# Two transformer layers with MLA, sparse attention, S5, mLSTM and PEER

A Trainium2 kernel in Tile, and a series of changes to it. Each change is traced through the code, then its result is given.

The residual `x` stays in SBUF while `mix1`, `peer`, `mix2` and a second `peer` add to it, each working on normalised, transposed activations `hh` and `hl`. Weights stream in through `weights`, are split into a high and a low part, and `mm3` accumulates three products per block in PSUM. Side work is written as Python generators in `K.bg`; `K.step(n)` visits them in turn, each `yield` charges its value against the credit, and an overshoot is carried into the next call. In `mix2` the lane `s5` runs 34 rounds over 32 blocks and then a short tail, next to the lanes `gates` and `heads`, while the main code projects and convolves. Tile derives the waits between conflicting accesses from the order in which they are traced, so the place at which a lane's code is traced decides what it reads and its rank within each tag.

## The inputs

The reference program's inputs, by name, type and shape:

~~~text
x: float32 [1, 256, 2048]
positions: int32 [1, 256]
norm_mix_g: float32 [1, 2048]
w_in: float32 [1, 2048, 7568]
mla_q_norm_g: float32 [1, 512]
mla_kv_norm_g: float32 [1, 256]
mla_w_uq: float32 [1, 512, 8, 192]
mla_w_uk: float32 [1, 256, 8, 128]
mla_w_uv: float32 [1, 256, 8, 128]
w_branch_a: float32 [1, 1024, 2048]
w_branch_b: float32 [1, 1024, 2048]
w_out: float32 [1, 2048, 2048]
norm_ffn_g: float32 [1, 2048]
peer_w_q: float32 [1, 2048, 8, 128]
peer_sub_keys: float32 [1, 8, 2, 128, 64]
peer_u: float32 [1, 16384, 2048]
peer_v: float32 [1, 16384, 2048]
norm_final_g: float32 [2048]
norm1_g_2: float32 [1, 2048]
w_in_2: float32 [1, 2048, 5128]
b_gates_2: float32 [1, 8]
conv_qk_w_2: float32 [1, 4, 2048]
mlstm_norm_g_2: float32 [1, 1024]
s5_lambda_re_2: float32 [1, 64, 64]
s5_lambda_im_2: float32 [1, 64, 64]
s5_log_dt_2: float32 [1, 64]
s5_b_re_2: float32 [1, 64, 64, 16]
s5_b_im_2: float32 [1, 64, 64, 16]
s5_c_re_2: float32 [1, 64, 16, 64]
s5_c_im_2: float32 [1, 64, 16, 64]
s5_d_2: float32 [1, 64, 16]
s5_glu_w_2: float32 [1, 64, 16, 32]
w_out_2: float32 [1, 2048, 2048]
norm2_g_2: float32 [1, 2048]
peer_wq_2: float32 [1, 2048, 2048]
peer_subkeys_2: float32 [1, 2, 128, 128]
peer_u_2: float32 [1, 16384, 2048]
peer_v_2: float32 [1, 16384, 2048]
final_g_2: float32 [2048]
~~~

## The kernel

This version passes the check below. Parts that the changes do not touch are left out, as marked.

~~~python
from contextlib import ExitStack
import numpy as np
import concourse.bass as bass
import concourse.tile as tile
from concourse import mybir
dt = mybir.dt
F32, F32R, F16, U32, I32 = dt.float32, dt.float32r, dt.float16, dt.uint32, dt.int32
AF = mybir.ActivationFunctionType
OP = mybir.AluOpType
AX = mybir.AxisListType
P = 128
T = 256
TB = 2
D = 2048
KD = D // P
EPS = 1e-6
LOW = -3.0e38
class Ctx:
    def __init__(self, ctx, tc):
        self.tc, self.nc = tc, tc.nc
        nc = self.nc
        pool = lambda name, bufs, **kw: ctx.enter_context(tc.tile_pool(name=name, bufs=bufs, **kw))
# ... lines 23 to 26 left out
        it = self.const.tile([P, P], F32, name="iota_f")
        nc.gpsimd.iota(it, pattern=[[1, P]], base=0, channel_multiplier=-1,
                       allow_small_or_imprecise_dtypes=True)
        self.diff = it
        self.ident = self.const.tile([P, P], F32, name="ident")
        nc.vector.tensor_scalar(self.ident, it, 0.0, None, op0=OP.is_equal)
        self.iota = self.const.tile([P, P], F16, name="iota_h")
        nc.gpsimd.iota(self.iota, pattern=[[1, P]], base=0, channel_multiplier=0,
                       allow_small_or_imprecise_dtypes=True)
        self.half_pi = self.const.tile([P, 1], F32, name="half_pi")
        nc.vector.memset(self.half_pi, float(np.pi / 2))
        self.x = self.state.tile([P, TB, D], F32, name="x")
        self.sq = self.state.tile([P, TB, 4], F32, name="x_sq")
        self.bg = []
        self.late = []
        self.credit = 0.0
    def defer(self, fn):
        self.late.append(fn)
    def flush(self):
        late, self.late = self.late, []
        for fn in late:
            fn()
    def load_x(self, src):
        for c in range(4):
            for tb in range(TB):
                cc = slice(c * 512, (c + 1) * 512)
                self.nc.sync.dma_start(self.x[:, tb, cc], src[tb * P:(tb + 1) * P, cc])
                self.square(tb, c)
    def square(self, tb, c):
        junk = self.ps.tile([P, 512], F32, name="ps_u", bufs=2)
        self.nc.scalar.activation(junk, self.x[:, tb, c * 512:(c + 1) * 512], AF.Square,
                                  accum_out=self.sq[:, tb, c:c + 1])
    def add_x(self, tb, c, ps, last=True):
        xx = self.x[:, tb, c * 512:(c + 1) * 512]
        self.nc.vector.tensor_tensor(xx, xx, ps, op=OP.add)
        if last:
            self.square(tb, c)
    def rstd_x(self):
        ss = self.wp.tile([P, TB], F32, name="ss", bufs=2)
        self.nc.vector.tensor_reduce(ss, self.sq, AX.X, OP.add)
        return self.rsqrt(ss, 1.0 / D, TB)
    def step(self, n):
        self.credit = min(self.credit, 0.0) + n
        idle = 0
        while self.credit > 0 and idle < len(self.bg):
            lane = self.bg.pop(0)
            try:
                took = next(lane)
            except StopIteration:
                continue
            self.bg.append(lane)
            self.credit -= took
            idle = 0 if took else idle + 1
    def lane(self):
        chain = []
        def run():
            while True:
                while not chain:
                    yield 0
                x = chain.pop(0)
                if x is None:
                    return
                yield from x
        self.bg.append(run())
        return chain
    def drain(self):
        while self.bg:
            self.credit = 0.0
            self.step(1)
    def weights(self, src, n=D, pool=0):
        nc = self.nc
        raw = self.wp.tile([P, D], F32, name="w_raw", bufs=2)
        nc.sync.dma_start(raw[:, :n], src)
        hi = self.wp.tile([P, D], F32R, name="w_hi", bufs=2)
        lo = self.wp.tile([P, D], F32R, name="w_lo", bufs=2)
        nc.scalar.copy(hi[:, :n], raw[:, :n])
        if pool:
            nc.gpsimd.tensor_tensor(lo[:, n - pool:n], raw[:, n - pool:n], hi[:, n - pool:n].bitcast(F32), op=OP.subtract)
        m = n - pool
        nc.vector.tensor_tensor(lo[:, :m], raw[:, :m], hi[:, :m].bitcast(F32), op=OP.subtract)
        return hi, lo
    def mm3(self, out, ah, al, bh, bl, start, stop):
        mm = self.nc.tensor.matmul
        mm(out, lhsT=ah, rhs=bh, start=start, stop=False)
        mm(out, lhsT=ah, rhs=bl, start=False, stop=False)
        mm(out, lhsT=al, rhs=bh, start=False, stop=stop)
    def split(self, hi, lo, src):
        self.nc.scalar.copy(hi, src)
        self.nc.vector.tensor_tensor(lo, src, hi.bitcast(F32), op=OP.subtract)
    def rstd(self, src, n, name):
        nc = self.nc
        junk = self.wp.tile([P, D], F32, name="junk", tag="big", bufs=2)
        ss = self.wp.tile([P, 1], F32, name=name, tag="rs", bufs=2)
        nc.scalar.activation(junk[:, :n], src, AF.Square, accum_out=ss)
        return self.rsqrt(ss, 1.0 / n)
    def rsqrt(self, ss, scale, w=1, p=P):
        nc = self.nc
        new = lambda nm: self.wp.tile([P, w], F32, name=nm, tag=nm + str(w), bufs=2)[:p]
        m = new("rs_m")
        nc.vector.tensor_scalar(m, ss, scale, EPS, op0=OP.mult, op1=OP.add)
        r = new("rs_r")
        nc.scalar.activation(r, m, AF.Sqrt)
        nc.vector.reciprocal(r, r)
        q = new("rs_q")
        nc.vector.tensor_tensor(q, r, r, op=OP.mult)
        nc.vector.tensor_tensor(q, q, m, op=OP.mult)
        nc.vector.tensor_scalar(q, q, -0.5, 1.5, op0=OP.mult, op1=OP.add)
        o = new("rs_o")
        nc.vector.tensor_tensor(o, r, q, op=OP.mult)
        return o
    def hT(self):
        return (self.state.tile([P, KD, T], F32R, name="hT_hi"),
                self.state.tile([P, KD, T], F32R, name="hT_lo"))
    def norm_T(self, g):
        nc = self.nc
        gt = self.wp.tile([P, KD], F32, name="gain_col", bufs=1)
# ... lines 143 to 145 left out
        for c in range(4):
            n = [self.wp.tile([P, 512], F32, name="normed", tag="two_a", bufs=2) for _ in range(TB)]
            for tb in range(TB):
                nc.vector.tensor_scalar(n[tb], self.x[:, tb, c * 512:(c + 1) * 512], rs[:, tb:tb + 1], None, op0=OP.mult)
            for i in range(0, 4, 2):
                ps = self.ps.tile([P, 2, T], F32, name="ps_g", bufs=2)
# ... lines 152 to 154 left out
                for j in range(2):
                    k = 4 * c + i + j
                    nc.scalar.activation(hh[:, k], ps[:, j], AF.Copy, scale=gt[:, k:k + 1])
                    nc.vector.scalar_tensor_tensor(hl[:, k], ps[:, j], gt[:, k:k + 1], hh[:, k].bitcast(F32),
                                                   op0=OP.mult, op1=OP.subtract)
        return hh, hl
    def norm_x(self, gb, dst=None):
        rs = self.rstd_x()
        for c in range(4):
            for tb in range(TB):
                cc = slice(c * 512, (c + 1) * 512)
                o = self.x[:, tb, cc]
                self.nc.vector.scalar_tensor_tensor(o, o, rs[:, tb:tb + 1], gb[:, cc], op0=OP.mult, op1=OP.mult)
                if dst is None:
                    self.square(tb, c)
                else:
                    self.nc.sync.dma_start(dst[tb * P:(tb + 1) * P, cc], o)
SEL = 16
NH = 8
HK = NH * SEL
GS = 2.0 ** 15
def peer(K, g, wq, keys, u, v, g_out, dst=None, later=None):
# ... lines 177 to 179 left out
    rp = ctx.enter_context(K.tc.tile_pool(name="route", bufs=1))
    kt = rp.tile([P, keys.shape[1], P], F32, name="keysT", tag="acts", bufs=4)
    nc.gpsimd.dma_start(kt, keys)
    hh, hl = K.norm_T(g)
    i1T = rp.tile([P, T], F32, name="i1T")
    i2T = rp.tile([P, T], F16, name="i2T")
    gh = rp.tile([P, T], F16, name="g_hi")
    gl = rp.tile([P, T], F16, name="g_lo")
    iota16 = rp.tile([P, SEL], F32, name="iota16")
    nc.vector.tensor_copy(iota16, K.iota[:, :SEL])
    vals = rp.tile([P, TB, 2 * NH, SEL], F32, name="vals")
    idx = rp.tile([P, TB, 2 * NH, SEL], U32, name="idx")
    def top16(vals, idx, s):
        nc.vector.max(vals[:, 0:8], s)
        nc.vector.max_index(idx[:, 0:8], vals[:, 0:8], s)
        nc.vector.match_replace(s, vals[:, 0:8], s, LOW)
        nc.vector.max(vals[:, 8:16], s)
        nc.vector.max_index(idx[:, 8:16], vals[:, 8:16], s)
    def first_tops(S, hp):
        for tb in range(TB):
            top16(vals[:, tb, hp], idx[:, tb, hp], S[:, tb])
            yield 1.0
    def cols(ps, w):
        for k in range(KD):
            K.mm3(ps, w[0][:, k * P:(k + 1) * P], w[1][:, k * P:(k + 1) * P],
                  hh[:, k], hl[:, k], k == 0, k == KD - 1)
    chain = K.lane()
    def scores(q, qt):
        halves = 2 if split_heads else 1
        sp = [K.ps.tile([P, TB, P], F32, name="ps_g", bufs=2) for _ in range(halves)]
        for tb in range(TB):
            tt = slice(tb * P, (tb + 1) * P)
            if split_heads:
                for h in range(2):
                    nc.tensor.matmul(sp[h][:, tb], lhsT=qt[h * 64:(h + 1) * 64, tt],
                                     rhs=kt[h * 64:(h + 1) * 64, q], start=True, stop=True)
            else:
                nc.tensor.matmul(sp[0][:, tb], lhsT=qt[:, tt], rhs=kt[:, q % 2], start=True, stop=True)
        for h in range(halves):
            S = rp.tile([P, TB, P], F32, name="scores", bufs=2)
# ... lines 220 to 222 left out
    for q in range(nq):
        w = K.weights(wq[q], pool=512)
        ps = K.ps.tile([P, T], F32, name="ps_u", bufs=2)
        cols(ps, w)
        qt = rp.tile([P, T], F32, name="qT", bufs=2)
# ... lines 228 to 230 left out
        last = (q, qt)
        K.step(3.0 if split_heads else 2.0)
    ready = [False] * TB
    RECTS = ((0, 1, 16), (1, 3, 8), (4, 4, 4), (8, 8, 2))
    NC = sum(n * m for _, n, m in RECTS)
    def routing(tb):
# ... lines 237 to 241 left out
        cand = K.wp.tile([P, NH, NC], F32, name="cand", tag="big", bufs=2)
        o = 0
        for a0, n, m in RECTS:
            B = [P, NH, n, m]
# ... lines 246 to 250 left out
        tv = rp.tile([P, NH, SEL], F32, name="tv")
        ti = rp.tile([P, NH, SEL], U32, name="ti")
# ... lines 253 to 255 left out
        new = lambda name, d=F32: rp.tile([P, NH, SEL], d, name=name)
        dif = new("dif")
        nc.vector.tensor_tensor(dif, tv, tv[:, :, 0:1].to_broadcast([P, NH, SEL]), op=OP.subtract)
        nc.scalar.activation(dif, dif, AF.Exp)
        p_, m1, ms, m3 = new("pos"), new("m1"), new("ms"), new("m3")
        pu, su, au = tv.bitcast(U32), ti, new("au", U32)
        v = nc.vector
        v.tensor_copy(p_, ti)
        v.tensor_scalar(m1, p_, 16.0, None, op0=OP.is_ge)
        v.tensor_scalar(ms, p_, 40.0, None, op0=OP.is_ge)
        v.tensor_scalar(m3, p_, 56.0, None, op0=OP.is_ge)
        v.tensor_tensor(ms, ms, m3, op=OP.add)
        v.scalar_tensor_tensor(m3, ms, 2.0, m1, op0=OP.mult, op1=OP.add)
        v.scalar_tensor_tensor(pu, m3, -8.0, p_, op0=OP.mult, op1=OP.add)
        v.tensor_tensor(m1, m1, ms, op=OP.add)
        v.tensor_scalar(su, m1, -1.0, 4.0, op0=OP.mult, op1=OP.add)
# ... lines 272 to 274 left out
        v.tensor_tensor(au, au, su, op=OP.logical_shift_left)
        v.tensor_tensor(m1, pu, au, op=OP.subtract)
        sm = rp.tile([P, NH], F32, name="sm")
        v.tensor_reduce(sm, dif, AX.X, OP.add)
        v.reciprocal(sm, sm)
        G = dif
# ... lines 281 to 283 left out
        for half, pf in enumerate((p_, m1)):
            oh = K.wp.tile([P, NH, SEL, SEL], F32, name="oh", tag="big", bufs=2)
# ... lines 286 to 292 left out
        idx2 = rp.tile([P, 2, HK], F32, name="idx2")
# ... lines 294 to 296 left out
        ps = K.ps.tile([P, 4, P], F32, name="ps_g", bufs=2)
# ... lines 298 to 303 left out
        nc.scalar.activation(gh[:, tt], ps[:, 2], AF.Copy, scale=GS)
        v.scalar_tensor_tensor(gl[:, tt], ps[:, 2], GS, gh[:, tt], op0=OP.mult, op1=OP.subtract)
        ready[tb] = True
        yield 0.5
    NJ = 64
    TG = 8
    st = {}
    def gates(r, on_pool):
        def prepare(t0):
            oh1 = K.wp.tile([P, TG, P], F16, name="oh1", tag="two_a", bufs=2)
# ... lines 314 to 316 left out
            oh2 = rp.tile([P, TG, NJ], F16, name="oh2", bufs=2)
# ... lines 318 to 320 left out
            rh = rp.tile([P, TG, NJ], F16, name="rh", bufs=2)
            rl = rp.tile([P, TG, NJ], F16, name="rl", bufs=2)
# ... lines 323 to 325 left out
        def use(t0, oh1, rh, rl):
            ps = K.ps.tile([P, TG, NJ], F32, name="ps_g", bufs=2)
# ... lines 328 to 357 left out
    for r in range(2):
        st.update(done=0, groups=0, A=[rp.tile([P, 16, T], F32, name="acts", tag="acts", bufs=4) for _ in range(4)])
        K.bg.append(gates(r, 8 if r else 5))
        for jp in range(NJ // 2):
            ps = K.ps.tile([P, 2, T], F32, name="ps_u", bufs=2)
# ... lines 363 to 368 left out
            if tg:
                tmp = K.wp.tile([P, 2, T], F32, name="act_tmp", tag="two_b", bufs=2)
# ... lines 371 to 378 left out
        for dh in range(2):
            acc = [[K.ps.tile([P, 512], F32, name="ps_v", bufs=4) for _ in range(2)] for _ in range(TB)]
            for jp in range(NJ // 2):
                wh, wl = K.weights(v[dh, r * NJ // 2 + jp])
                a = st["A"][jp // 8][:, (2 * jp) % 16:(2 * jp) % 16 + 2]
                ch = K.wp.tile([P, 2, T], F32R, name="coef_hi", tag="two_a", bufs=2)
                cl = K.wp.tile([P, 2, T], F32R, name="coef_lo", tag="two_b", bufs=2)
# ... lines 386 to 398 left out
    gb = rp.tile([P, D], F32, name="gain", tag="acts", bufs=4)
# ... lines 400 to 402 left out
NEG = -1.0e30
TWO_PI_SCALES = (2.0 ** 22, 2.0 ** 11, 1.0)
ROUND = 1.5 * 2.0 ** 23
# ... lines 406 to 419 left out
def reduce_angle(K, r, n, scales=TWO_PI_SCALES):
    nc = K.nc
    for s in scales:
        nc.vector.tensor_scalar(n, r, 1.0 / (2.0 * np.pi * s), ROUND, op0=OP.mult, op1=OP.add)
        nc.vector.tensor_scalar(n, n, ROUND, None, op0=OP.subtract)
        for c in two_pi_parts(s):
            nc.vector.scalar_tensor_tensor(r, n, -c, r, op0=OP.mult, op1=OP.add)
        yield 2
    nc.vector.tensor_scalar(r, r, 3.1415925, -3.1415925, op0=OP.min, op1=OP.max)
def mix1(K, I):
    nc, tc, ctx = K.nc, K.tc, ExitStack()
    mp = ctx.enter_context(tc.tile_pool(name="mix1", bufs=1))
    wt = lambda shape, name, bufs=2, dtype=F32, tag=None: mp.tile(shape, dtype, name=name, tag=tag or name, bufs=bufs)
    b8 = lambda shape, name, dtype=F32: mp.tile(shape, dtype, name=name, tag="b8", bufs=5)
    ps_g = lambda shape: K.ps.tile(shape, F32, name="ps_g", bufs=2)
    ps_u = lambda shape: K.ps.tile(shape, F32, name="ps_u", bufs=2)
    ps_v = lambda shape: K.ps.tile(shape, F32, name="ps_v", bufs=4)
    perm = wt([P, 3, P], "perm", 1)
    nc.gpsimd.dma_start(perm, I["rope_perm"])
    NF = 33
    fsel = K.wp.tile([NF, 3, P], F32, name="rope_sel", tag="big", bufs=2)
# ... lines 441 to 443 left out
    posi = K.wp.tile([NF, T], I32, name="posi", tag="two_a", bufs=2)
    pap = I["positions"]
    nc.gpsimd.dma_start(posi, bass.AP(tensor=pap.tensor, offset=pap.offset, ap=[[0, NF], [1, T]]))
    gq = K.wp.tile([P, 512], F32, name="gq", tag="two_b", bufs=2)
    nc.gpsimd.dma_start(gq, bass.AP(tensor=I["mla_q_norm_g"].tensor, offset=I["mla_q_norm_g"].offset, ap=[[0, P], [1, 512]]))
    gkv = K.wp.tile([P, 256], F32, name="gkv", tag="two_b", bufs=2)
# ... lines 450 to 457 left out
    def tables():
        buf = K.wp.tile([NF, 4, T], F32, name="angles", tag="big", bufs=2)
# ... lines 460 to 467 left out
        for kind in range(3):
# ... lines 469 to 473 left out
            yield 1
    def rows(src, n, kg, step=2):
        ps = [ps_v([P, 512]) for _ in range(TB)]
        for i in range(KD // kg):
# ... lines 478 to 488 left out
    def cols(out, w, off, nk, bh, bl):
        for k in range(nk):
            cc = slice(off + k * P, off + (k + 1) * P)
            K.mm3(out, w[0][:, cc], w[1][:, cc], bh[:, k], bl[:, k], k == 0, k == nk - 1)
    def norm_rows(ps, n, g, dst):
        nk = n // P
        nms = []
        for tb in range(TB):
            r = K.rstd(ps[tb][:, :n], n, "rs")
            nm = K.wp.tile([P, 512], F32, name="normed", tag="two_a", bufs=2)[:, :n]
            nc.vector.scalar_tensor_tensor(nm, ps[tb][:, :n], r, g, op0=OP.mult, op1=OP.mult)
            nms.append(nm)
        def rest():
            for tb, nm in enumerate(nms):
                pt = ps_g([P, 4, P])
                for i in range(nk):
                    nc.tensor.transpose(pt[:, i], nm[:, i * P:(i + 1) * P], K.ident)
                K.split(dst[:, 0, :, tb * P:(tb + 1) * P], dst[:, 1, :, tb * P:(tb + 1) * P], pt[:, :nk])
        K.defer(rest)
    def rope(dst, ps, kind, then=None):
        raw = K.wp.tile([P, T], F32, name="rope_raw", tag="two_a", bufs=2)
        nc.scalar.copy(raw, ps)
        def rest():
            pp = ps_g([P, T])
            nc.tensor.matmul(pp, lhsT=perm[:, kind], rhs=raw, start=True, stop=True)
            m = wt([P, T], "rope_m", 3, tag="one")
            nc.vector.tensor_tensor(m, pp, sinF[:, kind], op=OP.mult)
            nc.gpsimd.tensor_tensor(raw, raw, cosF[:, kind], op=OP.mult)
            nc.vector.tensor_tensor(dst, raw, m, op=OP.add)
            if then:
                then()
# ... lines 520 to 539 left out
    def in_t(i):
        w = K.weights(I["in_t"][i])
        ps = ps_u([P, T])
        cols(ps, w, 0, KD, hh, hl)
        K.flush()
        return ps
    def pads(dst, ps, kind):
        tmp = K.wp.tile([P, T], F32, name="pad_tmp", tag="two_a", bufs=2)
        def then():
            nc.scalar.copy(dst[0:64, 0], tmp[0:64])
            nc.scalar.copy(dst[64:P, 1], tmp[64:P])
        rope(tmp, ps, kind, then)
    pads(kpe, in_t(0), 0)
    qn = b8([P, 8, T], "q_nope")
    qp = K.wp.tile([P, 4, T], F32, name="q_pe", tag="big", bufs=2)
# ... lines 555 to 581 left out
    def attention(dst, scores, V, scale, bias):
        for hp in range(4):
            pT = wt([P, 2, TB, T], "probsT", 1, tag="four")
            for tb in range(TB):
                n = (tb + 1) * P
                S = ps_v([P, 2, T])
# ... lines 588 to 590 left out
                e = K.wp.tile([P, 2, T], F32, name="probs", tag="two_b", bufs=2)
# ... lines 592 to 625 left out
    def mla_scores(S, h, tb, n):
        tt = slice(tb * P, (tb + 1) * P)
        nc.tensor.matmul(S, lhsT=qn[:, h, tt], rhs=kn[:, h, :n], start=True, stop=False)
        nc.tensor.matmul(S, lhsT=qp[:, h // 2, tt], rhs=kpe[:, h % 2, :n], start=False, stop=True)
# ... lines 630 to 635 left out
    iq = K.wp.tile([P, 8, T], F32, name="iq", tag="big", bufs=2)
    for i in range(8):
        rope(iq[:, i], in_t(2 + i), 2)
        K.step(2)
    for i in range(2):
        rope(dkT[:, i], in_t(10 + i), 1)
        K.step(2)
    sel = wt([P, TB, T], "sel", 1)
    def indexer():
        for tb in range(TB):
            n = (tb + 1) * P
            acc = wt([P, T], "index", 1)[:, :n]
            for h in range(16):
                ps = ps_v([P, T])
                nc.tensor.matmul(ps[:, :n], lhsT=iq[:, h // 2, tb * P:(tb + 1) * P], rhs=kix[:, h % 2, :n],
                                 start=True, stop=True)
                rl = wt([P, T], "relu", 3, tag="one")
                nc.scalar.activation(rl[:, :n], ps[:, :n], AF.Relu, scale=0.125)
# ... lines 654 to 668 left out
    for i in range(8):
        rope(dq[:, i], in_t(12 + i), 1)
        K.step(3)
    def dsa_scores(S, h, tb, n):
        nc.tensor.matmul(S, lhsT=dq[:, h, tb * P:(tb + 1) * P], rhs=dkT[:, h // 4, :n], start=True, stop=True)
    ob = b8([P, 8, T], "o_dsa")
    K.flush()
# ... lines 676 to 678 left out
    def gate(i, dst):
        w = K.weights(I["in_gates"][i])
        ps = ps_u([P, T])
        cols(ps, w, 0, KD, hh, hl)
        nc.scalar.activation(dst, ps, AF.Sigmoid)
    for i in range(KD):
        gate(i, mg[:, i])
        K.step(4)
    K.drain()
    oT = []
# ... lines 689 to 708 left out
def out_proj(K, src, hh, hl, order=((0, 1, 2, 3),), per=1, ready=None):
    for c0 in range(0, 4, per):
        ps = [[K.ps.tile([P, 512], F32, name="ps_v", bufs=4) for _ in range(TB)] for _ in range(per)]
        for part, groups in enumerate(order):
            if ready and c0 == 0:
                ready(part)
            for c in range(per):
                for i in groups:
                    wh, wl = K.weights(src[(c0 + c) * 4 + i])
                    for kk in range(4):
                        k = i * 4 + kk
                        for tb in range(TB):
                            tt = slice(tb * P, (tb + 1) * P)
                            cc = slice(kk * 512, (kk + 1) * 512)
                            K.mm3(ps[c][tb], hh[:, k, tt], hl[:, k, tt], wh[:, cc], wl[:, cc],
                                  i == order[0][0] and kk == 0, i == order[-1][-1] and kk == 3)
                    K.step(3)
                if part == len(order) - 1:
                    for tb in range(TB):
                        K.add_x(tb, c0 + c, ps[c][tb])
NB = 32
MH = 4
def exp_exact(K, out, x, t, i):
    nc = K.nc
    v = nc.vector
    v.tensor_scalar(x, x, -87.0, 88.0, op0=OP.max, op1=OP.min)
    v.tensor_scalar(t, x, 1.4426950408889634, ROUND, op0=OP.mult, op1=OP.add)
    v.tensor_scalar(t, t, ROUND, None, op0=OP.subtract)
    v.tensor_scalar(i, t, 127.0, None, op0=OP.add)
    v.tensor_scalar(i, i, 23, None, op0=OP.logical_shift_left)
# ... lines 739 to 745 left out
def s5_prepare(K, I, dram):
    nc, v = K.nc, K.nc.vector
    prm = K.wp.tile([P, 64, NB], F32, name="s5_prm", tag="big", bufs=2)
# ... lines 749 to 769 left out
    v.tensor_tensor(ai, mag, s, op=OP.mult)
    v.tensor_scalar(ar, ar, 1.0, None, op0=OP.subtract)
    v.tensor_tensor(den, lr, lr, op=OP.mult)
    v.tensor_tensor(t, li, li, op=OP.mult)
# ... lines 774 to 781 left out
    v.tensor_tensor(t, ar, li, op=OP.mult)
    v.tensor_tensor(fi, fi, t, op=OP.subtract)
    v.tensor_tensor(fi, fi, den, op=OP.mult)
    yield 3
    Z = K.wp.tile([P, 2, NB, 32], F32, name="s5_z", tag="big", bufs=2)
# ... lines 787 to 789 left out
    half = [slice(0, 64), slice(64, P)]
    zz = lambda part, k: Z[half[k], part, :, k * 16:(k + 1) * 16]
    yield 3
    for part, x_, f, op in ((1, bi, fi, None), (0, br, fr, OP.subtract)):
        for k in range(2):
            v.tensor_tensor(zz(part, k), b3(x_)[half[k]], bc(f)[half[k]], op=OP.mult)
            if op:
                v.tensor_tensor(zz(0, k), zz(0, k), zz(1, k), op=op)
# ... lines 798 to 804 left out
    for i in range(4):
        ps = K.ps.tile([P, 2, 2, P], F32, name="ps_g", bufs=2)
        for part in range(2):
            for k in range(2):
                nc.tensor.transpose(ps[:, part, k], Z[:, part, 8 * i + 4 * k:8 * i + 4 * k + 4].rearrange("p a b -> p (a b)"), K.ident)
        nc.scalar.copy(Z[:, :, 8 * i:8 * i + 8].rearrange("p c a b -> p c (a b)"), ps.rearrange("p c k n -> p c (k n)"))
        yield 1.5
    nc.gpsimd.dma_start(dram["bt"], Z.rearrange("p c a b -> p (c a b)"))
    nc.gpsimd.dma_start(dram["mag"], mag)
    v.tensor_copy(pw[0][0], c)
    v.tensor_copy(pw[0][1], s)
    for k in range(1, 8):
        (a, b), (a2, b2) = pw[k - 1], pw[k]
        v.tensor_tensor(t, b, b, op=OP.mult)
        v.tensor_tensor(a2, a, a, op=OP.mult)
        v.tensor_tensor(a2, a2, t, op=OP.subtract)
        v.scalar_tensor_tensor(b2, a, 2.0, b, op0=OP.mult, op1=OP.mult)
        v.tensor_tensor(t, a2, a2, op=OP.mult)
# ... lines 823 to 828 left out
    CH = 2
    g = nc.gpsimd
    for ch in range(NB // CH):
        bb = slice(ch * CH, (ch + 1) * CH)
        buf = K.wp.tile([P, 2, CH, 2, T], F32, name="s5_tab", tag="big", bufs=2)
# ... lines 834 to 836 left out
        for k in range(8):
            n = 2 ** k
            B = [P, CH, 2, n]
            for m in range(2):
                g.tensor_tensor(tmp[:, m, :, :, :n], tab[:, :, :, :n], pw[k][m][:, bb, None, None].to_broadcast(B), op=OP.mult)
            g.tensor_tensor(tab[:, :, 0, n:2 * n], tmp[:, 0, :, 0, :n], tmp[:, 1, :, 1, :n], op=OP.subtract)
            g.tensor_tensor(tab[:, :, 1, n:2 * n], tmp[:, 0, :, 1, :n], tmp[:, 1, :, 0, :n], op=OP.add)
            yield 0.35
        g.dma_start(dram["tab"][bb].rearrange("b p n -> p b n"), tab.rearrange("p b c t -> p b (c t)"))
def s5_dram(K, ctx):
    dp = ctx.enter_context(K.tc.tile_pool(name="s5_dram", bufs=1, space=bass.MemoryType.DRAM))
    return dict(bt=dp.tile([P, D], F32, name="s5_bt"), mag=dp.tile([P, NB], F32, name="s5_mag"),
                tab=dp.tile([NB, P, 2 * T], F32, name="s5_rot"))
def mix2(K, I, dram):
    nc, tc, ctx = K.nc, K.tc, ExitStack()
    v, act, pe, g = nc.vector, nc.scalar, nc.tensor, nc.gpsimd
    mp = ctx.enter_context(tc.tile_pool(name="mix2", bufs=1))
    wt = lambda shape, name, bufs=1, dtype=F32, tag=None: mp.tile(shape, dtype, name=name, tag=tag or name, bufs=bufs)
    ps_g = lambda shape: K.ps.tile(shape, F32, name="ps_g", bufs=2)
    ps_u = lambda shape: K.ps.tile(shape, F32, name="ps_u", bufs=2)
    ps_v = lambda shape: K.ps.tile(shape, F32, name="ps_v", bufs=4)
    hh, hl = K.norm_T(I["norm1_g"])
    def load(shape, name, src, tag=None):
        t = wt(shape, name, tag=tag) if tag != "big" else K.wp.tile(shape, F32, name=name, tag="big", bufs=2)
        nc.gpsimd.dma_start(t, src)
        return t
    bt = load([P, 2, 8, P], "bt", dram["bt"].rearrange("p (a b c) -> p a b c", a=2, b=8), "big")
    ct = load([P, NB, 2, 32], "ct", I["s5_c"], "big")
    glu = load([P, 8, 2, P], "glu", I["s5_glu"])
    mag = load([P, NB], "mag", dram["mag"])
    dd = load([P, 8], "s5_dd", I["s5_d"])
    cw = load([P, 16, 4], "conv_w", I["conv_w"])
    ng = load([P, 8], "ml_g", I["mlstm_norm_g"])
    bg_ap = I["b_gates"]
    bgt = load([P, 8], "b_gates", bass.AP(tensor=bg_ap.tensor, offset=bg_ap.offset, ap=[[0, P], [1, 8]]))
    maskT = wt([P, P], "maskT")
    v.tensor_scalar(maskT, K.diff, 0.0, NEG, op0=OP.is_lt, op1=OP.mult)
    def in_cols(src):
        w = K.weights(src)
        ps = ps_u([P, T])
        for k in range(KD):
            cc = slice(k * P, (k + 1) * P)
            K.mm3(ps, w[0][:, cc], w[1][:, cc], hh[:, k], hl[:, k], k == 0, k == KD - 1)
        return ps
    uT = wt([P, 8, T], "uT")
    ys = wt([P, 8, T], "ys")
    have = dict(u=0)
    X, S, Y, rots = {}, {}, {}, {}
    def s5_in(b):
        i, q = divmod(b, 4)
        tab = wt([P, 2, T], "rot", 3)
        nc.sync.dma_start(tab, dram["tab"][b].rearrange("p (c t) -> p c t", c=2))
        rots[b] = cb, sb = [tab[:, k:k + 1].to_broadcast([P, 2, T]) for k in range(2)]
        rows = slice(32 * q, 32 * q + 32)
        px = ps_v([P, 2, T])
        for part in range(2):
            pe.matmul(px[:, part], lhsT=bt[rows, part, i], rhs=uT[rows, i], start=True, stop=True,
                      tile_position=(32 * q, 0))
        m1, m2 = wt([P, 2, T], "m1", 2), wt([P, 2, T], "m2", 2)
        v.tensor_tensor(m1, px, cb, op=OP.mult)
        v.tensor_tensor(m2, px, sb, op=OP.mult)
        X[b] = xt = K.wp.tile([P, 2, T], F32, name="s5_xt", tag="two_a", bufs=2)
        g.tensor_tensor(xt[:, 0], m1[:, 0], m2[:, 1], op=OP.add)
        g.tensor_tensor(xt[:, 1], m2[:, 0], m1[:, 1], op=OP.subtract)
    def s5_scan(b):
        xt = X.pop(b)
        cb, sb = rots.pop(b)
        mb = mag[:, b:b + 1].to_broadcast([P, T])
        st = wt([P, 2, T], "m1", 2)
        for part in range(2):
            v.tensor_tensor_scan(st[:, part], mb, xt[:, part], 0.0, op0=OP.mult, op1=OP.add)
        m3 = wt([P, 2, T], "m2", 2)
        m4 = K.wp.tile([P, 2, T], F32, name="s5_m4", tag="two_a", bufs=2)
        g.tensor_tensor(m3, st, cb, op=OP.mult)
        g.tensor_tensor(m4, st, sb, op=OP.mult)
        S[b] = m3, m4
    def s5_out(b):
        i, q = divmod(b, 4)
        rows = slice(32 * q, 32 * q + 32)
        m3, m4 = S.pop(b)
        s = K.wp.tile([P, 2, T], F32, name="s5_s", tag="two_b", bufs=2)
        g.tensor_tensor(s[:, 0], m3[:, 0], m4[:, 1], op=OP.add)
        g.tensor_tensor(s[:, 1], m3[:, 1], m4[:, 0], op=OP.subtract)
        if q == 0:
            Y[i] = ps_v([P, T])
        return lambda: s5_y(b, s)
    def s5_y(b, s):
        i, q = divmod(b, 4)
        rows = slice(32 * q, 32 * q + 32)
        for part in range(2):
            pe.matmul(Y[i][rows], lhsT=ct[:, b, part], rhs=s[:, part], start=part == 0, stop=part == 1,
                      tile_position=(0, 32 * q))
        if q < 3:
            return None
        yy = wt([P, T], "s5y", 2)
        v.scalar_tensor_tensor(yy, uT[:, i], dd[:, i:i + 1], Y.pop(i), op0=OP.mult, op1=OP.add)
        act.activation(yy, yy, AF.Gelu)
        return lambda: s5_glu(i, yy)
    def s5_glu(i, yy):
        ab = ps_g([P, 2, T])
        for part in range(2):
            pe.matmul(ab[:, part], lhsT=glu[:, i, part], rhs=yy, start=True, stop=True)
        sg = wt([P, T], "s5sg", 2)
        act.activation(sg, ab[:, 1], AF.Sigmoid)
        v.tensor_tensor(ys[:, i], sg, ab[:, 0], op=OP.mult)
    def s5():
        todo = []
        for n in range(NB + 2):
            while n < NB and n // 4 >= have["u"]:
                yield 0
            todo = [f for f in [fn() for fn in todo] if f]
            if n < NB:
                s5_in(n)
            if 1 <= n <= NB:
                s5_scan(n - 1)
            if n >= 2:
                todo.append(s5_out(n - 2))
            yield 2.0
        while todo:
            todo = [f for f in [fn() for fn in todo] if f]
            yield 0.5
    K.bg.append(s5())
    for i in range(8):
        act.copy(uT[:, i], in_cols(I["in2_u"][i]))
        have["u"] = i + 1
        K.step(2.8)
    va = wt([P, TB, MH, 257], "v_aug")
    v.memset(va[:, :, :, 256:257], 1.0)
    gate = wt([P, TB, 8], "gate")
    sel = wt([4, MH, P], "sel")
    v.tensor_copy(sel, K.ident[0:4, 0:4, None].to_broadcast([4, MH, P]))
    R = {}
    for c in range(3):
        ps = [ps_u([P, 512]) for _ in range(TB)]
        for i in range(4):
            wh, wl = K.weights(I["in2_v"][c * 4 + i], 4 * 344)
            for kk in range(4):
                k = 4 * i + kk
                cc = slice(kk * 344, (kk + 1) * 344)
                for tb in range(TB):
                    tt = slice(tb * P, (tb + 1) * P)
                    K.mm3(ps[tb][:, :344], hh[:, k, tt], hl[:, k, tt], wh[:, cc], wl[:, cc], k == 0, k == KD - 1)
            K.step(2.0)
        for tb in range(TB):
            a = c * 344
            while a < min((c + 1) * 344, 1024):
                h, o = divmod(a, 256)
                n = min(256 - o, (c + 1) * 344 - a)
                act.copy(va[:, tb, h, o:o + n], ps[tb][:, a - c * 344:a - c * 344 + n])
                a += n
            if c == 2:
                v.tensor_tensor(gate[:, tb], ps[tb][:, 336:344], bgt, op=OP.add)
    def gates():
        row = lambda name: wt([4, T], name)
        li, x, e, t, b, m = (row("row_" + n) for n in ("li", "x", "e", "t", "b", "m"))
        it = wt([4, T], "row_i", dtype=I32)
        ps = ps_g([4, 2, T])
        for tb in range(TB):
            for k in range(2):
                pe.transpose(ps[:, k, tb * P:(tb + 1) * P], gate[:, tb, 4 * k:4 * k + 4], K.ident)
        act.copy(li, ps[:, 0])
        act.copy(x, ps[:, 1])
# ... lines 999 to 1010 left out
        yield 3
        v.tensor_scalar(x, x, 0.0, None, op0=OP.min)
        v.scalar_tensor_tensor(x, t, -2.0, x, op0=OP.mult, op1=OP.add)
        one = wt([4, 1], "one")
        v.memset(one, 1.0)
        for c in range(TB):
            cc = slice(c * P, (c + 1) * P)
            v.tensor_tensor_scan(e[:, cc], one.to_broadcast([4, P]), x[:, cc], 0.0, op0=OP.mult, op1=OP.add)
        v.tensor_tensor(b, li, e, op=OP.subtract)
        yield 2
        m0 = wt([4, 1], "m0")
# ... lines 1022 to 1033 left out
        for tb in range(TB):
            pe.transpose(pc[:, tb], b[:, tb * P:(tb + 1) * P], K.ident[0:4, 0:4])
            pe.transpose(pc[:, 2 + tb], e[:, tb * P:(tb + 1) * P], K.ident[0:4, 0:4])
        pe.transpose(pc[:, 4], wl, K.ident[0:4, 0:4])
        col = wt([P, 5, 4], "col")
        act.copy(col[:, 0:2], pc[:, 0:2])
# ... lines 1040 to 1042 left out
        yield 1
    K.bg.append(gates())
    qT, kT = wt([P, 8, T], "qT"), wt([P, 8, T], "kT")
    so = wt([P, 8, T], "so")
    def conv(dst, ps, i):
        y = wt([P, T], "conv_y", 2, tag="s5y")
        act.activation(y, ps, AF.Copy, scale=cw[:, i, 3:4])
        for j in range(3):
            n = 3 - j
            v.scalar_tensor_tensor(y[:, n:], ps[:, :T - n], cw[:, i, j:j + 1], y[:, n:], op0=OP.mult, op1=OP.add)
        act.activation(dst, y, AF.Silu)
    def head(h):
        col = R["col"]
        pk = ps_g([P, 2, P])
        for i in range(2):
            pe.transpose(pk[:, i], kT[:, 2 * h + i, 0:P], K.ident)
        kw = wt([P, 2, P], "kw", 2, tag="s5sg")
        v.tensor_scalar(kw, pk, col[:, 4, h:h + 1], None, op0=OP.mult)
        nb = ps_g([P, T + P])
        pe.matmul(nb[:, 0:T], lhsT=sel[:, h], rhs=R["nm"], start=True, stop=True)
        pe.matmul(nb[:, T:T + P], lhsT=sel[:, h], rhs=R["sint"], start=True, stop=True)
        qs = wt([P, 2, P], "qs", 2, tag="m1")
        v.scalar_tensor_tensor(qs, qT[:, 2 * h:2 * h + 2, P:T], 1.0 / 16,
                               nb[:, None, T:T + P].to_broadcast([P, 2, P]), op0=OP.mult, op1=OP.mult)
        W = wt([P, 2, P], "W", 2, tag="m2")
# ... lines 1068 to 1072 left out
        for i in range(2):
            pc = ps_g([P, 257])
            pe.matmul(pc, lhsT=kw[:, i], rhs=va[:, 0, h], start=True, stop=True)
            act.copy(C0[:, i], pc)
        st = ps_g([P, 2, P])
        for c in range(2):
            cc = slice(c * P, (c + 1) * P)
            for i in range(2):
                pe.matmul(st[:, c], lhsT=kT[:, 2 * h + i, cc], rhs=qT[:, 2 * h + i, cc], start=i == 0, stop=i == 1)
        v.scalar_tensor_tensor(W, st, 1.0 / 16, W, op0=OP.mult, op1=OP.mult)
        yield 2
        for c in range(2):
            num = ps_g([P, 257])
            pe.matmul(num, lhsT=W[:, c], rhs=va[:, c, h], start=True, stop=c == 0)
            if c == 1:
                for i in range(2):
                    pe.matmul(num, lhsT=qs[:, i], rhs=C0[:, i], start=False, stop=i == 1)
            den = wt([P, 1], "den", 2)
            v.tensor_scalar(den, num[:, 256:257], -1.0, None, op0=OP.mult)
# ... lines 1092 to 1102 left out
            for i in range(2):
                pe.transpose(pt[:, i], hn[:, i * P:(i + 1) * P], K.ident)
            for i in range(2):
                o = so[:, 2 * h + i, c * P:(c + 1) * P]
                v.scalar_tensor_tensor(o, pt[:, i], ng[:, 2 * h + i:2 * h + i + 1], o, op0=OP.mult, op1=OP.mult)
            yield 1
    ready = dict(h=0)
    def heads():
        for h in range(MH):
            while ready["h"] <= h:
                yield 0
            yield from head(h)
    K.bg.append(heads())
    for i in range(8):
        act.activation(so[:, i], in_cols(I["in2_o"][i]), AF.Sigmoid)
        K.step(2.8)
    for h in range(MH):
        for i in range(4):
            dst = (qT if i < 2 else kT)[:, 2 * h + i % 2]
            conv(dst, in_cols(I["in2_qk"][4 * h + i]), 4 * h + i)
            K.step(2.8)
        ready["h"] = h + 1
    ch, cl = K.hT()
    def before(part):
        if part == 1:
            K.drain()
        src, k = (ys, 8) if part == 0 else (so, 0)
        for q in range(0, 8, 4):
            K.split(ch[:, k + q:k + q + 4], cl[:, k + q:k + q + 4], src[:, q:q + 4])
    out_proj(K, I["w_out_2"], ch, cl, ((2, 3), (0, 1)), 2, before)
    ctx.close()
def _ws(w):
    d, c = w.shape
    return np.ascontiguousarray(w.reshape(d // 128, 128, c // 128, 128).transpose(2, 1, 0, 3)).reshape(c // 128, 128, d)
def _rows(w, kg):
    d, n = w.shape
    return np.ascontiguousarray(w.reshape(d // (128 * kg), kg, 128, n).transpose(0, 2, 1, 3)).reshape(-1, 128, kg * n)
def _chunks(w, n, kg):
    return np.concatenate([_rows(w[:, i:i + n], kg) for i in range(0, w.shape[1], n)])
# ... lines 1142 to 1183 left out
def layout2(a):
# ... lines 1185 to 1202 left out
    c = np.zeros((2, 64, 32, 2, 2, 16), np.float32)
    for part, n in enumerate(("s5_c_re_2", "s5_c_im_2")):
        x = get(n).reshape(32, 2, 16, 64)
        for g in range(2):
            c[g, :, :, part, g, :] = x[:, g].transpose(2, 0, 1)
    o["s5_c"] = c.reshape(128, 32, 2, 32)
    o["s5_d"] = np.ascontiguousarray(get("s5_d_2").reshape(8, 128).T)
# ... lines 1210 to 1216 left out
def layout_peer(wq, keys, u, v):
    wq = np.asarray(wq)[0].reshape(2048, -1)
    k = np.asarray(keys)[0]
    if k.ndim == 4:
        k = np.ascontiguousarray(k.transpose(1, 3, 0, 2)).reshape(128, 8, 128)
    else:
        k = np.ascontiguousarray(k.transpose(2, 0, 1))
    u = np.ascontiguousarray(np.asarray(u)[0].reshape(128, 128, 16, 128).transpose(1, 3, 2, 0)).reshape(128, 128, 2048)
    v = np.ascontiguousarray(np.asarray(v)[0].reshape(128, 64, 2, 2, 1024).transpose(3, 1, 0, 2, 4)).reshape(2, 64, 128, 2048)
    return _ws(wq), k, u, v
def layout(a):
    o = layout1(a)
    o.update(layout2(a))
    o["x"] = np.ascontiguousarray(np.asarray(a["x"])[0])
    o["p1_q"], o["p1_k"], o["p1_u"], o["p1_v"] = layout_peer(a["peer_w_q"], a["peer_sub_keys"], a["peer_u"], a["peer_v"])
    o["p2_q"], o["p2_k"], o["p2_u"], o["p2_v"] = layout_peer(a["peer_wq_2"], a["peer_subkeys_2"], a["peer_u_2"], a["peer_v_2"])
    for n, m in (("norm_mix_g", "norm_mix_g"), ("norm_ffn_g", "norm_ffn_g"), ("norm1_g", "norm1_g_2"), ("norm2_g", "norm2_g_2")):
        o[n] = np.ascontiguousarray(np.asarray(a[m])[0].reshape(16, 128).T)
    o["norm_final_g"] = np.ascontiguousarray(np.asarray(a["norm_final_g"]))
    o["final_g"] = np.ascontiguousarray(np.asarray(a["final_g_2"]))
    return o
def program(tc, I, out):
    with ExitStack() as ctx:
        K = Ctx(ctx, tc)
        K.load_x(I["x"])
        dram = s5_dram(K, ctx)
        mix1(K, I)
        peer(K, I["norm_ffn_g"], I["p1_q"], I["p1_k"], I["p1_u"], I["p1_v"], I["norm_final_g"],
             later=s5_prepare(K, I, dram))
        mix2(K, I, dram)
        peer(K, I["norm2_g"], I["p2_q"], I["p2_k"], I["p2_u"], I["p2_v"], I["final_g"], dst=out)
def kernel(**inputs):
    import concourse.bacc as bacc
    from concourse.bass_utils import run_bass_kernel_spmd
    arrays = layout(inputs)
    nc = bacc.Bacc("TRN2", target_bir_lowering=False, num_devices=1)
    I = {n: nc.dram_tensor("in_" + n, a.shape, dt.from_np(a.dtype), kind="ExternalInput").ap() for n, a in arrays.items()}
    out = nc.dram_tensor("out", (T, D), F32, kind="ExternalOutput").ap()
    with tile.TileContext(nc) as tc:
        program(tc, I, out)
    r = run_bass_kernel_spmd(nc, [{"in_" + n: a for n, a in arrays.items()}], core_ids=[0])
    return r.results[0]["out"].reshape(1, T, D)
~~~

## The check

Each version is built for the chip and then run in the instruction-level simulator with its race detector on. The run must end, and the outputs must be finite and agree with the reference within bounds. A version can fail by a data race (a PSUM bank conflict among them), a semaphore race, a deadlock, NaN or inf, wrong values, a read of memory that it has not written, or a refusal by the build. The simulator fills memory that was never written with NaN and refuses most reads of bytes that still belong to an earlier tile. Tile gives a tile its slot at its first write; tiles of one tag take their slots in the order in which the code first writes them, while other ready work may be reordered; a deadlock over slots is found when the kernel is built.

## Change 1, to the kernel above

~~~diff
--- before.py
+++ after.py
@@ -860,7 +860,7 @@
         t = wt(shape, name, tag=tag) if tag != "big" else K.wp.tile(shape, F32, name=name, tag="big", bufs=2)
         nc.gpsimd.dma_start(t, src)
         return t
-    bt = load([P, 2, 8, P], "bt", dram["bt"].rearrange("p (a b c) -> p a b c", a=2, b=8), "big")
+    bt = load([P, 8, 2, P], "bt", dram["bt"].rearrange("p (a b c) -> p a b c", a=8, b=2), "big")
     ct = load([P, NB, 2, 32], "ct", I["s5_c"], "big")
     glu = load([P, 8, 2, P], "glu", I["s5_glu"])
     mag = load([P, NB], "mag", dram["mag"])
@@ -890,7 +890,7 @@
         rows = slice(32 * q, 32 * q + 32)
         px = ps_v([P, 2, T])
         for part in range(2):
-            pe.matmul(px[:, part], lhsT=bt[rows, part, i], rhs=uT[rows, i], start=True, stop=True,
+            pe.matmul(px[:, part], lhsT=bt[rows, i, part], rhs=uT[rows, i], start=True, stop=True,
                       tile_position=(32 * q, 0))
         m1, m2 = wt([P, 2, T], "m1", 2), wt([P, 2, T], "m2", 2)
         v.tensor_tensor(m1, px, cb, op=OP.mult)
~~~

The load of `bt` in `mix2` now views each row of `dram["bt"]` as eight blocks of two parts, and `s5_in` indexes it as `bt[rows, i, part]`. Two things are to be checked: whether the order in which `s5_prepare` stores `Z` into `dram["bt"]` is the order of the new view, and whether each `lhsT` slice still matches the rows of `uT` and the `tile_position`.

`s5_prepare` allocates `Z` as `[P, 2, NB, 32]` and stores it with `Z.rearrange("p c a b -> p (c a b)")`. A row of `dram["bt"]` is therefore 2048 elements with `part` outermost: the 128 elements for `part` and group `i` start at (8·part + i)·128. The new view has eight blocks of two, so `bt[rows, i, part]` starts at (2i + part)·128. The two agree only where i = 7·part, that is at (i, part) = (0, 0) and (7, 1). The other 14 of 16 slices are wrong: `bt[rows, 0, 1]` is stored block 1, which belongs to part 0 of group 1.

For the second place, `rows` is 32q to 32q+32 in both `lhsT` and `rhs=uT[rows, i]`, and `tile_position=(32 * q, 0)` names the same row tile, as the Trainium skill's TensorE page requires. Both views give a 32 × 128 `lhsT`, so shapes and partitions match and nothing is refused.

`px` is thus formed from finite but foreign coefficients. They pass through `s5_scan`, `s5_y` and `ys` into `out_proj`, and the output has wrong values.

Verdict: it gives wrong values.

Result: the version gave wrong values.

~~~text
output 0 (1, 256, 2048): relative error 4.815e-02 (under 2e-2 is asked for); farthest at (0, 239, 1833): 0.6911059617996216 for 0.3243180513381958
~~~

## Change 2, to the kernel above

~~~diff
--- before.py
+++ after.py
@@ -915,8 +915,8 @@
         rows = slice(32 * q, 32 * q + 32)
         m3, m4 = S.pop(b)
         s = K.wp.tile([P, 2, T], F32, name="s5_s", tag="two_b", bufs=2)
-        g.tensor_tensor(s[:, 0], m3[:, 0], m4[:, 1], op=OP.add)
-        g.tensor_tensor(s[:, 1], m3[:, 1], m4[:, 0], op=OP.subtract)
+        v.tensor_tensor(s[:, 0], m3[:, 0], m4[:, 1], op=OP.add)
+        v.tensor_tensor(s[:, 1], m3[:, 1], m4[:, 0], op=OP.subtract)
         if q == 0:
             Y[i] = ps_v([P, T])
         return lambda: s5_y(b, s)
@@ -951,7 +951,7 @@
                 s5_scan(n - 1)
             if n >= 2:
                 todo.append(s5_out(n - 2))
-            yield 2.0
+            yield 3.4
         while todo:
             todo = [f for f in [fn() for fn in todo] if f]
             yield 0.5
~~~

The two operations that form `s` in `s5_out` move from `g` to `v`, and each round of `s5` now yields 3.4 instead of 2.0. Two things are to be checked: whether the slots of `m3`, `m4` and `s` can always be freed for the next round and for `head`, and whether `s5_glu` has written every `ys[:, i]` before `before(0)` splits `ys`.

`m3` has tag `m2`, `m4` has `two_a` and `s` has `two_b`. `v` forms `s` from the same tiles in the same call, so those reads still release `m3` and `m4`, and the move holds no slot longer.

The loops of `mix2` grant 8×2.8 + 12×2.0 + 24×2.8 = 113.6. The lane must be charged 34×3.4 + 0.5 = 116.1 before `s5_glu(7)`, so `before(0)` reads an unwritten `ys[:, 7]`. The slots fail earlier, at the build. `out_proj` with `per=2` opens four `ps_v` accumulators on four slots until part 1 ends. `Y[i]`, also `ps_v`, is first written in round 4i+3 and last read in round 4i+6.

If round 4i+3 is the last one traced before the fourth accumulator is first written, `Y[i]` and three accumulators fill the tag, and the fourth waits for `Y[i]`. That needs `s5_scan(4i+3)`, whose `st` (tag `m1`) stands behind the `m1` of `s5_in(4i+4)`, whose `px` stands behind the fourth accumulator. Cut off elsewhere, the next `px` waits for accumulators; part 1 needs `so` from `head(3)`, whose `qs` stands behind that `px`'s `m1`. Deadlock.

Verdict: it deadlocks.

Result: the version deadlocked.

~~~text
DeadlockException: Deadlock detected!
Tile ps_v_25224 (needed by I-25343, InstMatmult from kernel.py::110) is waiting for a slot of tag 'ps_v' (without tag= or offset=, a tile's tag is its name) of pool 'psum' (bufs=4); all of that tag's slots are held by ps_v_25145, ps_v_25221, ps_v_25222, ps_v_25223.
Tile w_hi_25762 (needed by I-25764, InstTensorCopy from kernel.py::102) is waiting for a slot of tag 'w_hi' (without tag= or offset=, a tile's tag is its name) of pool 'weights' (bufs=2); all of that tag's slots are held by w_hi_25336, w_hi_25390.
Tile w_raw_25826 (needed by I-25827, InstDMACopy from kernel.py::99) is waiting for a slot of tag 'w_raw' (without tag= or offset=, a tile's tag is its name) of pool 'weights' (bufs=2); all of that tag's slots are held by w_raw_25760, w_raw_25790.
[cut]
~~~

## Change 3, to the kernel above

~~~diff
--- before.py
+++ after.py
@@ -959,7 +959,7 @@
     for i in range(8):
         act.copy(uT[:, i], in_cols(I["in2_u"][i]))
         have["u"] = i + 1
-        K.step(2.8)
+        K.step(3.4)
     va = wt([P, TB, MH, 257], "v_aug")
     v.memset(va[:, :, :, 256:257], 1.0)
     gate = wt([P, TB, 8], "gate")
@@ -976,7 +976,7 @@
                 for tb in range(TB):
                     tt = slice(tb * P, (tb + 1) * P)
                     K.mm3(ps[tb][:, :344], hh[:, k, tt], hl[:, k, tt], wh[:, cc], wl[:, cc], k == 0, k == KD - 1)
-            K.step(2.0)
+            K.step(2.3)
         for tb in range(TB):
             a = c * 344
             while a < min((c + 1) * 344, 1024):
~~~

The calls of `K.step` in the `in2_u` and `in2_v` loops of `mix2` now grant 3.4 and 2.3 instead of 2.8 and 2.0. Two things are to be checked: whether each `s5_in` traced in these steps reads only columns of `uT` already written, and whether the slots `s5` takes can all be freed while the `ps_u` accumulators of the `in2_v` loop are held.

`have["u"] = i + 1` is set after `act.copy(uT[:, i], ...)`, and a round n below `NB` passes only once `n // 4` is below `have["u"]`. The first step traces rounds 0 and 1, which read column 0. Eight grants of 3.4 make 27.2, so 14 rounds of 2.0 are traced; round 13 reads `uT[:, 3]`. In the `in2_v` loop all eight columns exist. Every `s5_in` therefore follows the copy of its column, whatever the grant, and Tile makes its matmul wait.

The two accumulators of the `in2_v` loop hold both `ps_u` slots across four calls of `K.step`. The loop otherwise takes only `w_raw`, `w_hi`, `w_lo` and `gate`. `s5` takes `rot`, `ps_v`, `ps_g`, `m1`, `m2`, `two_a`, `two_b`, `s5y` and `s5sg`, a disjoint set, so the grant alters no order within a tag here. `px` is freed by two multiplies; `Y[i]` lives from round 4i+3 to 4i+6 and `Y[i+1]` starts in 4i+7, so three `ps_v` slots rotate.

After 54.8 granted, 28 rounds stand traced; the rest costs 12.5 before `ys` is complete, well inside what follows.

Verdict: it passes the check.

Result: the version passed the check.

## Change 4, to the kernel above

~~~diff
--- before.py
+++ after.py
@@ -1115,12 +1115,12 @@
     K.bg.append(heads())
     for i in range(8):
         act.activation(so[:, i], in_cols(I["in2_o"][i]), AF.Sigmoid)
-        K.step(2.8)
+        K.step(3.4)
     for h in range(MH):
         for i in range(4):
             dst = (qT if i < 2 else kT)[:, 2 * h + i % 2]
             conv(dst, in_cols(I["in2_qk"][4 * h + i]), 4 * h + i)
-            K.step(2.8)
+            K.step(3.4)
         ready["h"] = h + 1
     ch, cl = K.hT()
     def before(part):
~~~

The calls of `K.step` in the `in2_o` and `in2_qk` loops of `mix2` now grant 3.4 instead of 2.8. Two things are to be checked: whether each `head(h)` runs only after `gates` has filled `R` and `conv` has written its columns of `qT` and `kT`, and whether the slots that `s5`, `conv` and `head` share under `m1`, `m2`, `s5y` and `s5sg` can always be freed.

`heads` yields 0 while `ready["h"] <= h`, and `ready["h"] = h + 1` is set after the four `conv` calls that write columns 2h and 2h+1 of `qT` and `kT`. `head(h)` therefore follows its columns at any grant. Before `ready["h"]` becomes 1 there are 8 + 4 steps of 3.4, which is 40.8, and the carried debt is 1.6. `s5` has 24 rounds behind it, so it needs 10×2.0 + 2×0.5 = 21.0. The printed yields of `gates` are 3, 2 and 1. These 27.0 fit into 39.2, where the kernel above, with the same yields, has 32.0, and `step` keeps visiting the lanes while credit lasts, so `gates` has filled `R` before `head(0)` starts.

The same sum ends `s5` before `head(0)`. From there, in the lines printed, `m1` holds only `qs`, `m2` only `W` and `s5sg` only `kw`, two slots each, and `yield from head(h)` runs one head at a time. In `s5y`, the `y` of `conv` is read by its own Silu in the same call, while a `yy` of `s5` occupies one of two slots until the lane's next turn. No first write waits for a tile whose reader stands behind it.

Verdict: it passes the check.

Result: the version passed the check.
